# Background pacing of the convolution pipeline and wider reuse of stored low weight halves

A Trainium2 kernel in Tile, reviewed for correctness before it was run.

## The reference

~~~python
import math
import jax, jax.numpy as jnp
from jax import lax
import numpy as np
D_MODEL = 2048
BATCH = 1
SEQ = 2048
DEPTH = 1
D_MIX = D_MODEL
C_CONV = D_MIX // 2
HEAD_DIM = 64
N_HEADS = (D_MIX - C_CONV) // HEAD_DIM
N_KV = 2
GROUP = N_HEADS // N_KV
ATTN_W = N_HEADS * HEAD_DIM
KV_W = N_KV * HEAD_DIM
CONV_WIDTH = 31
WINDOW = 128
BLOCK = 128
LN_EPS = 1e-5
NEG_INF = -1e30
DEEPNORM_ALPHA = (2 * DEPTH) ** 0.25
DEEPNORM_BETA = (8 * DEPTH) ** -0.25
SPLIT_SIZES = (C_CONV, C_CONV, C_CONV, ATTN_W, KV_W, KV_W, ATTN_W)
D_IN = sum(SPLIT_SIZES)
SPLIT_POINTS = tuple(int(p) for p in np.cumsum(SPLIT_SIZES)[:-1])
kernel_name = "hybrid_conformer_conv_swa_sink_deepnorm"
def layer_norm(x, g, b):
    xf = x.astype(jnp.float32)
    mu = jnp.mean(xf, axis=-1, keepdims=True)
    var = jnp.mean(jnp.square(xf - mu), axis=-1, keepdims=True)
    y = (xf - mu) * lax.rsqrt(var + LN_EPS)
    return (y * g.astype(jnp.float32) + b.astype(jnp.float32)).astype(x.dtype)
def conformer_conv_branch(u_val, u_glu, conv_w, conv_b, ln_g, ln_b):
    h = u_val * jax.nn.sigmoid(u_glu)
    h = lax.conv_general_dilated(
        h, conv_w[:, None, :].astype(h.dtype), window_strides=(1,),
        padding=[(CONV_WIDTH - 1, 0)],
        dimension_numbers=("NWC", "WIO", "NWC"),
        feature_group_count=C_CONV) + conv_b
    h = layer_norm(h, ln_g, ln_b)
    return jax.nn.silu(h)
def swa_sink_attention(q, k, v, sinks):
    B, S, _ = q.shape
    nb = S // BLOCK
    q = q.reshape(B, nb, BLOCK, N_KV, GROUP, HEAD_DIM)
    k = k.reshape(B, nb, BLOCK, N_KV, HEAD_DIM)
    v = v.reshape(B, nb, BLOCK, N_KV, HEAD_DIM)
    pad = ((0, 0), (1, 0), (0, 0), (0, 0), (0, 0))
    kk = jnp.concatenate([jnp.pad(k, pad)[:, :-1], k], axis=2)
    vv = jnp.concatenate([jnp.pad(v, pad)[:, :-1], v], axis=2)
    scale = HEAD_DIM ** -0.5
    scores = jnp.einsum("bnqkgd,bnskd->bnkgqs", q, kk).astype(jnp.float32) * scale
    qi = jnp.arange(BLOCK)[:, None]
    si = jnp.arange(2 * BLOCK)[None, :]
    diff = qi + BLOCK - si
    band = (diff >= 0) & (diff < WINDOW)
    blk = jnp.arange(nb)[:, None, None]
    valid = band[None] & ((blk > 0) | (si >= BLOCK)[None])
    scores = jnp.where(valid[None, :, None, None], scores, NEG_INF)
    sink = sinks.astype(jnp.float32).reshape(1, 1, N_KV, GROUP, 1, 1)
    m = jnp.maximum(jnp.max(scores, axis=-1, keepdims=True), sink)
    p = jnp.exp(scores - m)
    denom = jnp.sum(p, axis=-1, keepdims=True) + jnp.exp(sink - m)
    probs = (p / denom).astype(vv.dtype)
    out = jnp.einsum("bnkgqs,bnskd->bnqkgd", probs, vv)
    return out.reshape(B, S, ATTN_W)
def hybrid_layer(x, w_in, b_in, conv_w, conv_b, conv_ln_g, conv_ln_b, sinks,
                 w_out, b_out, ln_g, ln_b):
    proj = jnp.einsum("bsd,de->bse", x, w_in) + b_in
    c_val, c_glu, c_gate, q, k, v, a_gate = jnp.split(proj, SPLIT_POINTS, axis=-1)
    y_conv = conformer_conv_branch(c_val, c_glu, conv_w, conv_b, conv_ln_g, conv_ln_b)
    y_conv = y_conv * jax.nn.silu(c_gate)
    y_attn = swa_sink_attention(q, k, v, sinks) * jax.nn.silu(a_gate)
    y = jnp.concatenate([y_conv, y_attn], axis=-1)
    y = jnp.einsum("bse,ed->bsd", y, w_out) + b_out
    return layer_norm(DEEPNORM_ALPHA * x + y, ln_g, ln_b)
def setup_inputs(seed: int = 0) -> dict:
    key = jax.random.key(seed)
    ks = jax.random.split(key, 12)
    f32 = jnp.float32
    x = jax.random.normal(ks[0], (BATCH, SEQ, D_MODEL), f32)
    w_in = jax.random.normal(ks[1], (DEPTH, D_MODEL, D_IN), f32) * D_MODEL ** -0.5
    b_in = jax.random.normal(ks[2], (DEPTH, D_IN), f32) * 0.02
    conv_w = jax.random.normal(ks[3], (DEPTH, CONV_WIDTH, C_CONV), f32) * CONV_WIDTH ** -0.5
    conv_b = jax.random.normal(ks[4], (DEPTH, C_CONV), f32) * 0.02
    conv_ln_g = 1.0 + 0.1 * jax.random.normal(ks[5], (DEPTH, C_CONV), f32)
    conv_ln_b = 0.02 * jax.random.normal(ks[6], (DEPTH, C_CONV), f32)
    sinks = 0.5 * jax.random.normal(ks[7], (DEPTH, N_HEADS), f32)
    w_out = (jax.random.normal(ks[8], (DEPTH, D_MIX, D_MODEL), f32)
             * D_MIX ** -0.5 * DEEPNORM_BETA)
    b_out = jax.random.normal(ks[9], (DEPTH, D_MODEL), f32) * 0.02
    ln_g = 1.0 + 0.1 * jax.random.normal(ks[10], (DEPTH, D_MODEL), f32)
    ln_b = 0.02 * jax.random.normal(ks[11], (DEPTH, D_MODEL), f32)
    return {"x": x, "w_in": w_in, "b_in": b_in, "conv_w": conv_w, "conv_b": conv_b,
            "conv_ln_g": conv_ln_g, "conv_ln_b": conv_ln_b, "sinks": sinks,
            "w_out": w_out, "b_out": b_out, "ln_g": ln_g, "ln_b": ln_b}
def reference(x, w_in, b_in, conv_w, conv_b, conv_ln_g, conv_ln_b, sinks,
              w_out, b_out, ln_g, ln_b):
    h = x
    for l in range(DEPTH):
        h = hybrid_layer(h, w_in[l], b_in[l], conv_w[l], conv_b[l], conv_ln_g[l],
                         conv_ln_b[l], sinks[l], w_out[l], b_out[l], ln_g[l], ln_b[l])
    return h
_drawn_inputs = setup_inputs
def setup_inputs(seed=0):
    import zlib
    import numpy as np
    out = dict(_drawn_inputs(seed))
    spreads = {}
    factors = {'b_in': 8.0,
     'conv_b': 8.0,
     'conv_ln_g': 3.658,
     'conv_ln_b': 8.0,
     'sinks': 8.0,
     'b_out': 3.325,
     'ln_b': 2.926}
    for name, (base, spread) in spreads.items():
        noise = np.random.default_rng([zlib.crc32(name.encode()), seed]).standard_normal(out[name].shape)
        drawn = base * np.exp(spread * noise) if base else spread * noise
        out[name] = __import__('jax').numpy.asarray(drawn.astype(out[name].dtype))
    for name, factor in factors.items():
        out[name] = (out[name] * factor).astype(out[name].dtype)
    return out
~~~

## The kernel before

This version passed the check below.

Parts that the change does not touch are left out, as marked.

~~~python
from collections import deque
import concourse.bass as bass
import concourse.tile as tile
from concourse import mybir
from concourse.masks import make_identity, make_lower_triangular, make_upper_triangular
from concourse._compat import with_exitstack
F32 = mybir.dt.float32
F32R = mybir.dt.float32r
I32 = mybir.dt.int32
U32 = mybir.dt.uint32
AF = mybir.ActivationFunctionType
ALU = mybir.AluOpType
AX = mybir.AxisListType
P = 128
S = 2048
D = 2048
CC = 1024
NH = 16
HD = 64
TAPS = 31
EPS = 1e-5
ALPHA = 2.0 ** 0.25
NEG = -1e30
SC = 512
NCH = S // SC
NB = SC // P
KT = D // P
NSLOT = 69
WARM = 10
STEP, SHARE = 5.44, 0.865
BESIDE = {"att_scores": 2.0, "att_transpose": 0.4, "att_values": 1.0}
PRODS = {"gate": (1, 2, 5, 6, 3, 7, 4), "out": (1, 2, 6, 5, 3, 7, 4)}
O_BIN, O_CW, O_CB, O_CG, O_CBE, O_SK = 0, 42, 42 + 248, 298, 306, 314
NCONST = 330
def col_tiles():
    order = [("k", 0), ("v", 0), ("cval", 0), ("cglu", 0)]
    order += [("q", j) for j in range(4)] + [("cval", 1), ("cglu", 1)] + [("q", j) for j in range(4, 8)]
    for j in range(2, 8):
        order += [("cval", j), ("cglu", j)]
    order += [("ag", j) for j in range(8)] + [("cgate", j) for j in range(8)]
    return order
class Metered:
    def __init__(self, engine):
        self.engine, self.us = engine, 0.0
    def __getattr__(self, op):
        f = getattr(self.engine, op)
        def call(**kw):
            t = kw["in_"] if op in ("tensor_reduce", "bn_stats", "bn_aggr") else kw["out"]
            n = 1
            for d in t.shape[1:]:
                n *= d
            self.us += 0.16 + n / 960 + (0.06 if op == "scalar_tensor_tensor" else 0.0)
            return f(**kw)
        return call
@with_exitstack
def hybrid_layer_kernel(ctx, tc, x, xT, w_first, w_in, w_out, consts, b_out, ln_g, ln_b, out):
    nc = tc.nc
    V, A, G, T = Metered(nc.vector), nc.scalar, nc.gpsimd, nc.tensor
    ORDER = col_tiles()
    const = ctx.enter_context(tc.tile_pool(name="const", bufs=1))
    slots = ctx.enter_context(tc.tile_pool(name="slots", bufs=NSLOT))
    wraw = ctx.enter_context(tc.tile_pool(name="wraw", bufs=3))
    wspl = ctx.enter_context(tc.tile_pool(name="wspl", bufs=3))
    hpool = ctx.enter_context(tc.tile_pool(name="hpool", bufs=3))
    small = ctx.enter_context(tc.tile_pool(name="small", bufs=4))
    dram = ctx.enter_context(tc.tile_pool(name="dram", bufs=1, space=bass.MemoryType.DRAM))
    ps_acc = ctx.enter_context(tc.tile_pool(name="ps_acc", bufs=2, space=bass.MemoryType.PSUM))
    ps_cv = ctx.enter_context(tc.tile_pool(name="ps_cv", bufs=2, space=bass.MemoryType.PSUM))
    ps_sc = ctx.enter_context(tc.tile_pool(name="ps_sc", bufs=1, space=bass.MemoryType.PSUM))
    ps_pt = ctx.enter_context(tc.tile_pool(name="ps_pt", bufs=1, space=bass.MemoryType.PSUM))
    ps_pv = ctx.enter_context(tc.tile_pool(name="ps_pv", bufs=1, space=bass.MemoryType.PSUM))
    queue = []
    def dma(out, in_):
        if queue:
            with tc.issue_after(queue.pop()):
                queue.append(nc.sync.dma_start(out=out, in_=in_).ins)
        else:
            queue.append(nc.sync.dma_start(out=out, in_=in_).ins)
    def slot(name, dt=F32):
        return slots.tile([P, 512], dt, tag="slot", name=name)
    def acc_bank(name):
        return ps_acc.tile([P, 512], F32, tag="acc", name=name)
    def cv_bank(name):
        return ps_cv.tile([P, 512], F32, tag="cv", name=name)
    def left_banks(name):
        return [f(f"{name}_{i}") for i, f in enumerate((acc_bank, acc_bank, cv_bank, cv_bank))]
    def score_banks(name):
        sc = ps_sc.tile([P, 2, 512], F32, tag="sc", name=f"{name}_s")
        return [sc[:, 0, :], sc[:, 1, :]]
    def right_banks(name):
        return score_banks(name) + [ps_pt.tile([P, 512], F32, tag="pt", name=f"{name}_t"),
                                    ps_pv.tile([P, 512], F32, tag="pv", name=f"{name}_v")]
    cst = const.tile([P, NCONST], F32, name="cst")
    ident = const.tile([P, P], F32, name="ident")
    make_identity(nc, ident)
    m_le = const.tile([P, P], F32, name="m_le")
    make_upper_triangular(nc, m_le, val=1.0, diag=True)
    m_gt = const.tile([P, P], F32, name="m_gt")
    make_lower_triangular(nc, m_gt, val=1.0, diag=False)
    m_jgt = const.tile([P, P], F32, name="m_jgt")
    make_upper_triangular(nc, m_jgt, val=1.0, diag=False)
    ones = const.tile([P, P], F32R, name="ones")
    G.memset(ones.bitcast(F32), 1.0 / CC)
    nk = const.tile([P, 3], F32, name="nk")
    for k, val in enumerate((-1.25, 1.875, 1.5)):
        G.memset(nk[:, k:k + 1], val)
    negc = const.tile([P, 1], F32, name="negc")
    G.memset(negc, NEG)
    ks = [const.tile([P, 5 * P], F32R, name=f"ks{kv}") for kv in range(2)]
    kl = [const.tile([P, 5 * P], F32R, name=f"kl{kv}") for kv in range(2)]
# ... lines 111 to 114 left out
    vt = const.tile([P, 5, 2, P], F32R, name="vt")
# ... lines 116 to 124 left out
    def rsqrt_steps(v, y, tmp):
        st = [
            lambda: V.tensor_scalar(out=tmp.bitcast(I32), in0=v.bitcast(I32), scalar1=1, scalar2=None,
                                    op0=ALU.logical_shift_right),
            lambda: V.tensor_scalar(out=y.bitcast(I32), in0=tmp.bitcast(I32), scalar1=-1, scalar2=1597463007,
                                    op0=ALU.mult, op1=ALU.add),
        ]
        for _ in range(3):
            st += [
                lambda: V.tensor_tensor(out=tmp, in0=v, in1=y, op=ALU.mult),
                lambda: V.tensor_tensor(out=tmp, in0=tmp, in1=y, op=ALU.mult),
                lambda: V.tensor_scalar(out=tmp, in0=tmp, scalar1=-0.5, scalar2=1.5, op0=ALU.mult, op1=ALU.add),
                lambda: V.tensor_tensor(out=y, in0=y, in1=tmp, op=ALU.mult),
            ]
        return st
    def half_silu_parts(src, scale, bias, name):
        u, t = slot(name + "u"), slot(name + "t")
        A.activation(out=u, in_=src, func=AF.Identity, scale=scale, bias=bias)
        A.activation(out=t, in_=src, func=AF.Tanh, scale=scale, bias=bias)
        return u, t
    def silu_mul(dst, u, t):
        V.scalar_tensor_tensor(out=dst, in0=t, scalar=1.0, in1=u, op0=ALU.add, op1=ALU.mult)
    xraw = {}
    xs = {}
    yr = {}
    yraw = {}
    yc = {}
    tq = deque()
    cq = deque()
    later = []
    st = {}
    def run_bg(n=None):
        if n is None:
            us = STEP + sum(BESIDE.get(f.__name__, 0.0) for f, *_ in att.get(st["n"], []))
            st["spare"] = min(st.get("spare", 0.0), 1.0) + us * SHARE
        while n or n is None:
            was = V.us
            if n is None and was - st.get("seen", 0.0) > st["spare"]:
                break
            if tq:
                tq.popleft()()
            else:
                next(convs)
                if n is None and V.us == was:
                    break
            n = n and n - 1
        if n is None:
            st["spare"] -= V.us - st.get("seen", 0.0)
            st["seen"] = V.us
    half = const.tile([P, 42 + 16], F32, name="half")
    nsink = const.tile([P, 16], F32, name="nsink")
    def load_consts():
        dma(out=cst, in_=consts)
        V.tensor_scalar(out=half[:, 0:42], in0=cst[:, O_BIN:O_BIN + 42], scalar1=0.5, scalar2=None, op0=ALU.mult)
        V.tensor_scalar(out=half[:, 42:58], in0=cst[:, O_CG:O_CG + 16], scalar1=0.5, scalar2=None, op0=ALU.mult)
# ... lines 180 to 189 left out
    hd = [dram.tile([P, 30 + S], F32, tag=f"hd{j}", name=f"hd{j}") for j in range(8)]
    def load_h(c, j):
        h = hpool.tile([P, SC + 30], F32, tag="h", name=f"h{c}_{j}")
        dma(out=h, in_=hd[j][:, c * SC:c * SC + SC + 30])
        return h
    def conv_pump():
        ahead = None
        while True:
            if not (ahead or cq):
                yield
                continue
            if not ahead:
                ahead = (*cq[0], load_h(*cq.popleft()))
                n = st["n"]
                while st["n"] < n + 2:
                    yield
            c, j, h = ahead
            ahead = (*cq[0], load_h(*cq.popleft())) if cq else None
            acc = cv_bank(f"cv{c}_{j}")
            a = st["conv", c, j] = slot(f"conv{c}_{j}")
            for t in range(TAPS):
                w, x_ = cst[:, O_CW + j * TAPS + t:O_CW + j * TAPS + t + 1], h[:, t:t + SC]
                if t == 0:
                    V.tensor_scalar(out=acc, in0=x_, scalar1=w, scalar2=cst[:, O_CB + j:O_CB + j + 1],
                                    op0=ALU.mult, op1=ALU.add)
                else:
                    V.scalar_tensor_tensor(out=a if t == TAPS - 1 else acc, in0=x_, scalar=w, in1=acc,
                                           op0=ALU.mult, op1=ALU.add)
                yield
            if j:
                s = slot(f"csum{c}_{j}")
                G.tensor_tensor(out=s, in0=st["csum"], in1=a, op=ALU.add)
                a = s
            st["csum"] = a
            if j == 7:
                split_sum("csplit", a, f"cs{c}")
                later.append((st["n"] + 3, lambda c=c: conv_mean(c)))
    convs = conv_pump()
    def split_sum(key, src, name):
        hi, lo = st[key] = slot(name + "h", F32R), slot(name + "l", F32R)
        copy(hi, src)
        lo_part(V, lo, src, hi)
    def mean_bcast(key, name):
        hi, lo = st.pop(key)
        ps = cv_bank(name)
        T.matmul(ps, ones, hi, start=True, stop=False)
        T.matmul(ps, ones, lo, start=False, stop=True)
        return ps
    def conv_mean(c):
        ps = mean_bcast("csplit", f"mu{c}")
        mu = slot(f"mus{c}")
        copy(mu, ps)
        def sub(j):
            def f():
                a = st["conv", c, j]
                V.tensor_tensor(out=a, in0=a, in1=mu, op=ALU.subtract)
                q = slot(f"sq{c}_{j}")
                A.activation(out=q, in_=a, func=AF.Square)
                if j == 0:
                    st["vsum"] = q
                else:
                    s = slot(f"vsum{c}_{j}")
                    G.tensor_tensor(out=s, in0=st["vsum"], in1=q, op=ALU.add)
                    st["vsum"] = s
                if j == 7:
                    split_sum("vsplit", st["vsum"], f"vs{c}")
                    later.append((st["n"] + 3, lambda: conv_var(c)))
            return f
        tq.extend(sub(j) for j in range(8))
    def conv_var(c):
        ps = mean_bcast("vsplit", f"var{c}")
        v, y, tmp = slot(f"v{c}"), slot(f"rstd{c}"), slot(f"nt{c}")
        V.tensor_scalar(out=v, in0=ps, scalar1=EPS, scalar2=None, op0=ALU.add)
        tq.extend(rsqrt_steps(v, y, tmp))
        def fin(j):
            def f():
                a = st.pop(("conv", c, j))
                V.tensor_tensor(out=a, in0=a, in1=y, op=ALU.mult)
                u, t = half_silu_parts(a, half[:, 42 + j:43 + j], half[:, 50 + j:51 + j], f"cn{c}_{j}")
                silu_mul(u, u, t)
                store_later(od[c, 8 + j], u, 5)
            return f
        tq.extend(fin(j) for j in range(8))
    def att_scores(c, r, b):
        sc = ps_sc.tile([P, 4, 256], F32, tag="sc", name=f"sc{c}_{r}_{b}")
        for kv in range(2):
            for i in range(2):
# ... lines 277 to 282 left out
        copy(p3, sc[:, :, P:256])
        if c == 0 and b == 0:
            V.copy_predicated(out=p3, mask=bc(m_jgt).bitcast(U32), data=negc.unsqueeze(2).broadcast_to([P, 4, P]))
        else:
            V.copy_predicated(out=p3, mask=bc(m_jgt).bitcast(U32), data=sc[:, :, 0:P])
        sm = small.tile([P, 5, 4], F32, tag="sm", name=f"sm{c}_{r}_{b}")
        V.tensor_reduce(out=sm[:, 0, :], in_=p3, op=ALU.max, axis=AX.X)
        V.scalar_tensor_tensor(out=sm[:, 1, :], in0=sm[:, 0, :], scalar=-(HD ** -0.5), in1=nsink[:, 4 * r:4 * r + 4],
                               op0=ALU.mult, op1=ALU.min)
        V.tensor_tensor(out=sm[:, 2, :], in0=sm[:, 1, :], in1=cst[:, O_SK + 4 * r:O_SK + 4 * r + 4], op=ALU.add)
        for u in range(4):
# ... lines 294 to 301 left out
    def att_transpose(c, r, b):
        pr = st.pop(("p", r, b))
        pt = ps_pt.tile([P, 4, P], F32, tag="pt", name=f"pt{c}_{r}_{b}")
# ... lines 305 to 307 left out
        for n, m in (("c", m_le), ("u", m_gt)):
# ... lines 309 to 312 left out
            lo_part(G, lo, raw, hi)
            res.append((hi, lo))
        st["pm", r, b] = res
    def att_values(c, r, b):
        res = st.pop(("pm", r, b))
        pv = ps_pv.tile([P, 2, 256], F32, tag="pv", name=f"pv{c}_{r}_{b}")
        for kv in range(2):
            mv = slice(kv * 256, kv * 256 + 256)
            mm = []
            for n, (hi, lo) in enumerate(res):
                v = vt[:, b + 1 - n]
                mm.append((pv[:, kv, :], v[:, kv, :], hi[:, mv]))
                mm.append((pv[0:HD, kv, :], v[:, kv, 0:HD], lo[:, mv]))
            mm = [mm[0], mm[1], mm[3], mm[2]]
            for n, (o, l, m) in enumerate(mm):
                T.matmul(o, l, m, start=(n == 0), stop=(n == len(mm) - 1))
        o = small.tile([P, 2, P], F32, tag="o", name=f"o{c}_{r}_{b}")
        cols = slice(b * P, (b + 1) * P)
# ... lines 331 to 343 left out
    def evac_in(c, t, kind, j, ps):
        b1, bh = bin_col(t), half[:, t:t + 1]
        if kind == "cval":
            u = st["u"] = slot(f"gu{c}_{j}")
            A.activation(out=u, in_=ps, func=AF.Identity, scale=0.5, bias=bh)
        elif kind == "cglu":
            g = slot(f"gt{c}_{j}")
            A.activation(out=g, in_=ps, func=AF.Tanh, scale=0.5, bias=bh)
            u = st["u"]
            silu_mul(u, u, g)
            store_later(hd[j][:, 30 + c * SC:30 + c * SC + SC], u)
            later.append((st["n"] + 3, lambda: cq.append((c, j))))
        elif kind == "k":
            for kv in range(2):
                rows = slice(kv * HD, (kv + 1) * HD)
                for dst in (rows, slice((1 - kv) * HD, (2 - kv) * HD)):
                    A.activation(out=ks[kv][dst, P:5 * P], in_=ps[rows], func=AF.Identity, bias=b1[rows])
                V.scalar_tensor_tensor(out=kl[kv][rows, P:5 * P], in0=ps[rows], scalar=b1[rows],
                                       in1=ks[kv][rows, P:5 * P].bitcast(F32), op0=ALU.add, op1=ALU.subtract)
        elif kind == "q":
            st["q", j] = [slot(f"q{kv}_{c}_{j}", F32R) for kv in range(2)]
            for kv in range(2):
# ... lines 366 to 370 left out
        elif kind == "v":
            raw = slot(f"vraw{c}")
            A.activation(out=raw, in_=ps, func=AF.Identity, bias=b1)
            pt = ps_pt.tile([P, 4, P], F32, tag="pt", name=f"vT{c}")
# ... lines 375 to 392 left out
    def z_done(c, s, d, spill=False):
        z = st["z", c, s, d] = st.pop(("zx", c, s, d))
        if ("bn", c, s) not in st:
            st["bn", c, s] = small.tile([P, 4, 6], F32, tag="bn", name=f"bn{c}_{s}", bufs=16)
        V.bn_stats(out=st["bn", c, s][:, d, :], in_=z)
        if spill:
            t = zd[c, s, d] = dram.tile([P, 512], F32, tag=f"zd{c}_{s}_{d}", name=f"zd{c}_{s}_{d}")
# ... lines 400 to 406 left out
    def evac_out(blk, i, dp, tp):
        ps = st["banks", dp][tp]
        c11, c12, c21, c22 = (2 * blk, tp, dp), (2 * blk, tp, dp + 2), (2 * blk + 1, tp, dp), (2 * blk + 1, tp, dp + 2)
        if i == 1:
            u = st["U", dp, tp] = slot(f"U{blk}_{dp}_{tp}")
            copy(u, ps)
            add(st["zx", *c11], ps)
        elif i == 2:
            add(st["zx", *c11], ps)
            z_done(*c11, spill=True)
        elif i == 6:
            add(st["U", dp, tp], ps)
            add(st["zx", *c12], st["U", dp, tp])
        elif i == 7:
            u = st["U", dp, tp]
            add(u, ps)
            add(st["zx", *c22], u)
            z_done(*c22)
        elif i == 4:
            add(st["zx", *c21], ps)
            z_done(*c21)
        elif i == 5:
            add(st["zx", *c12], ps)
            add(st["zx", *c22], ps)
        else:
            add(st["zx", *c12], ps)
            z_done(*c12)
    def evac_gate(blk, i, dp, tp, ps):
        j = dp * 4 + tp
        if i in (1, 5):
            t = st["U" if i == 1 else "W", j] = slot(f"g{i}_{blk}_{j}")
            copy(t, ps)
            return
# ... lines 440 to 448 left out
        if i == 7:
            w = st.pop(("W", j))
            add(w, u)
            gate_done(2 * blk + 1, 8 + j, w)
        elif i == 4:
            gate_done(2 * blk + 1, j, st.pop(("U", j)))
    def gate_done(c, e, z):
# ... lines 456 to 460 left out
        def f():
            silu_mul(z, z, t)
            V.tensor_tensor(out=z, in0=z, in1=o, op=ALU.mult)
            store_y(c, e, z)
        later.append((st["n"] + 1, f))
    NEW = {1: ((0, 0),), 6: ((0, 2),), 5: ((1, 2),), 7: ((1, 0),)}
    yd = {(c, e): dram.tile([P, 512], F32, tag=f"y{c}_{e}", name=f"yd{c}_{e}") for c in range(NCH) for e in range(16)}
    od = {(c, e): dram.tile([P, 512], F32, tag=f"o{c}_{e}", name=f"od{c}_{e}") for c in range(NCH) for e in range(16)}
    zd = {}
    def store_later(dst, src, wait=2):
        later.append((st["n"] + wait, lambda: dma(out=dst, in_=src)))
    def store_y(c, e, t):
        store_later(yd[c, e], t, 3)
    TAKES = {"out": {1: ((0, 0),), 2: ((0, 8),), 6: ((1, 0), (1, 8), (0, 0)), 7: ((0, 0), (1, 0)), 4: ((1, 8),),
# ... lines 475 to 477 left out
    OPS = {"out": {6: (ALU.add, ALU.subtract), 7: (ALU.subtract,), 5: (ALU.add,), 3: (ALU.add, ALU.subtract)},
           "gate": {5: (ALU.add,), 6: (ALU.subtract,), 3: (ALU.subtract,), 7: (ALU.subtract,)}}
    def load_y(what, blk, i, k):
        r = yraw[what, blk, i, k] = []
        for h, e in TAKES[what][i]:
            t = slot(f"yr{what}{blk}_{i}_{k}_{len(r)}")
            dma(out=t, in_=yd[2 * blk + h, e + k] if what == "out" else xT[2 * blk + h, e + k])
            r.append(t)
    def gen_y(what, blk, i, k):
        t, *more = yraw.pop((what, blk, i, k))
        if i == 3:
            more.append(st.pop(("S", k)))
        if what == "gate" and i == 6:
            t, more = st["S", k], [t]
        for op, b in zip(OPS[what].get(i, ()), more):
            V.tensor_tensor(out=t, in0=t, in1=b, op=op)
        if i == 5:
            st["S", k] = t
        hi, lo = yc[what, blk, i, k] = [slot(f"y{x}{what}{blk}_{i}_{k}", F32R) for x in "hl"]
        copy(hi, t)
        lo_part(V, lo, t, hi)
    pieces = [(what, dp, p) for what in ("gate", "out") for dp in range(2) for p in range(4)]
    tsum = {(i, *q): dram.tile([P, 1024], F32, tag=f"T{i}_{q}", name=f"T{i}_{q[0]}{q[1]}_{q[2]}")
            for i in (5, 6, 7, 4) for q in pieces}
    olo = {(i, *q): dram.tile([P, 1024], F32, tag=f"O{i}_{q}", name=f"O{i}_{q[0]}{q[1]}_{q[2]}")
           for i in range(1, 8) for q in pieces if q[2] % 2 == 0}
    wlo = {n: dram.tile([P, 1024], F32, tag=f"wlo{n}", name=f"wlo{n}") for n in range(8, 44)}
    def quarter(what, dp, p, a, b):
        if what == "out":
            return [(slice(0, 1024), w_out[dp + 2 * b, p + 4 * a])]
        return [(slice(t * 256, t * 256 + 256), w_in[22 + 8 * b + 4 * dp + t, a][:, p * 256:p * 256 + 256])
                for t in range(4)]
    def tsum_load(what, dp, p, kk):
        w = slice(kk * 512, kk * 512 + 512)
        b = st["tb", what, dp, p, kk] = [slot(f"tb{what}{dp}_{p}_{kk}_{n}") for n in range(4)]
        for t, (u, v) in zip(b, ((0, 0), (0, 1), (1, 0), (1, 1))):
            for cols, src in quarter(what, dp, p, u, v):
                if what == "out":
                    dma(out=t, in_=src[:, w])
                elif w.start <= cols.start < w.stop:
                    dma(out=t[:, cols.start - w.start:cols.stop - w.start], in_=src)
    def tsum_part(what, dp, p, kk, i):
        w = slice(kk * 512, kk * 512 + 512)
        b11, b12, b21, b22 = st["tb", what, dp, p, kk]
        t = {1: b11, 2: b21, 3: b22, 5: b11, 7: b12, 6: b22, 4: b21}[i]
        ab = {5: (b12, b11), 7: (b22, b12), 6: (b22, b11), 4: (b21, b22)}.get(i)
        if ab:
            G.tensor_tensor(out=t, in0=ab[0], in1=ab[1], op=ALU.subtract)
            store_later(tsum[i, what, dp, p][:, w], t, 4)
        if p % 2 == 0:
            hi, lo = slot(f"th{what}{dp}_{p}_{kk}_{i}", F32R), slot(f"tl{what}{dp}_{p}_{kk}_{i}", F32R)
            copy(hi, t)
            lo_part(G, lo, t, hi)
            store_later(olo[i, what, dp, p][:, w], lo.bitcast(F32), 4)
        if i == 4:
            st.pop(("tb", what, dp, p, kk))
    def norm_small(c, ss):
        n = len(ss)
        mv = small.tile([P, 4, 2], F32, tag="mv", name=f"mv{c}_{ss[0]}")
        w = small.tile([P, 4, 4], F32, tag="w", name=f"w{c}_{ss[0]}")
        for k, s in enumerate(ss):
            V.bn_aggr(out=mv[:, k, :], in_=st["bn", c, s])
        V.tensor_scalar(out=w[:, 0, 0:n], in0=mv[:, 0:n, 1], scalar1=EPS, scalar2=None, op0=ALU.add)
        for f in rsqrt_steps(w[:, 0, 0:n], w[:, 1, 0:n], w[:, 2, 0:n]):
            f()
        for k, s in enumerate(ss):
            st["nrm", c, s] = (mv[:, k, 0:1], w[:, 1, k:k + 1], w[:, 3, k:k + 1])
        if c == 2:
            V.scalar_tensor_tensor(out=w[:, 3, 0:n], in0=mv[:, 0:n, 0], scalar=-1.0, in1=w[:, 1, 0:n],
                                   op0=ALU.mult, op1=ALU.mult)
# ... lines 548 to 562 left out
    def out_norm(c):
# ... lines 564 to 569 left out
        def fin(n):
            def f():
                if n + 2 < 16:
                    d, s = units[n + 2]
                    load_z(c, s, d)
                if n < 16:
                    d, s = units[n]
                    if s == 0 and d < 3:
                        load_gb(c, d + 1)
                    norm_unit(c, s, d)
                    later.append((st["n"] + 4, lambda: store(c, s, d)))
            return f
        return [first] + [fin(n) for n in range(16)]
    PER = 52
    steps = []
    for c in range(NCH):
        steps += [("first", c, p) for p in range(8)]
        steps += [("in", c, t, *ORDER[t], hf) for t in range(4, 22) for hf in range(2)]
        steps += [("last", c, p) for p in range(8)]
    OUT0 = len(steps)
    prods = [(what, blk, i) for what in ("gate", "out") for blk in range(2) for i in PRODS[what]]
    steps += [(*q, dp, p) for q in prods for dp in range(2) for p in range(4)]
    TAIL = len(steps) - 4
    strassen = ("gate", "out")
    raws, splits, los = {}, {}, {}
    def w_src(n):
        s = steps[n]
        whole = slice(0, 1024)
        if s[0] == "first":
            return [(whole, w_first[s[2]])]
        if s[0] == "in":
            return [(whole, w_in[s[2] - 4, s[5]])]
        if s[0] == "last":
            p = s[2]
            return [(slice(t * 256, t * 256 + 256), w_in[18 + t, p // 4][:, p % 4 * 256:p % 4 * 256 + 256])
                    for t in range(4)]
        what, _, i, dp, p = s
        if i in (1, 2, 3):
            return quarter(what, dp, p, i != 1, i == 3)
        return [(whole, tsum[i, what, dp, p])]
    def load_w(n, parts=1):
        if n >= len(steps) or n in raws or n > TAIL:
            return
        t = raws[n] = wraw.tile([P, 1024], F32, tag="raw", name=f"wr{n}")
        for cols, src in w_src(n):
            for i in range(parts):
                w = slice(i * 1024 // parts, (i + 1) * 1024 // parts) if parts > 1 else cols
                dma(out=t[:, w], in_=src[:, w] if parts > 1 else src)
                yield
    def has_lo(n):
        kind = steps[n][0]
        return n >= PER if kind == "in" else kind in strassen and steps[n][4] % 2 == 0
    def lo_src(n):
        s = steps[n]
        return olo[s[2], s[0], s[3], s[4]] if s[0] in strassen else wlo[n % PER]
    def load_lo(n):
        if PER <= n <= TAIL and n not in los and has_lo(n):
            t = los[n] = wspl.tile([P, 1024], F32R, tag="wl", name=f"wl{n}")
            dma(out=t.bitcast(F32), in_=lo_src(n))
    def split_w(n, parts=1):
        if n > TAIL or n in splits:
            return
        t = raws[n]
        hi = wspl.tile([P, 1024], F32R, tag="wh", name=f"wh{n}")
        lo = los[n] if has_lo(n) else wspl.tile([P, 1024], F32R, tag="wl", name=f"wl{n}")
        for i in range(parts):
            w = slice(i * 1024 // parts, (i + 1) * 1024 // parts)
            copy(hi[:, w], t[:, w])
            if not has_lo(n):
                lo_part(V if n < 8 else G, lo[:, w], t[:, w], hi[:, w])
        los[n] = lo
        splits[n] = ((hi[:, 0:512], hi[:, 512:1024]), (lo[:, 0:512], lo[:, 512:1024]))
    def tail_w(n):
        raw, hi, lo = ([slot(f"w{x}{n}_{i}", F32 if x == "r" else F32R) for i in range(2)] for x in "rhl")
        src = w_src(n)[0][1]
        for i in range(2):
# ... lines 646 to 650 left out
        def split():
            for r, h, l in zip(raw, hi, lo):
                copy(h, r)
                if not has_lo(n):
                    lo_part(G, l, r, h)
        st["tailw", n] = split
    att = {}
    def at(n, *what):
        att.setdefault(n, []).append(what)
    for c in range(NCH):
        base = c * PER
        for m in range(16):
            for k, f in enumerate((att_scores, att_transpose, att_values)):
                at(base + 13 + 3 * m // 2 + (0, 3, 6)[k], f, c, m // 4, m % 4)
        for p in range(8):
            for k in (2 * p, 2 * p + 1):
                if c + 1 < NCH:
                    at(base + 45 + p, load_x, c + 1, k)
                    at(base + 46 + p, split_x, c + 1, k)
                elif p < 4:
                    at(base + 46 + p, load_y, *prods[0], k)
                    at(base + 47 + p, gen_y, *prods[0], k)
# ... lines 673 to 678 left out
    for m, q in enumerate(prods[1:]):
        for k in range(8):
            at(OUT0 + 8 * m + k - (k > 0), load_y, *q, k)
            at(OUT0 + 8 * m + k, gen_y, *q, k)
    ps = None
    def mm3(o, lh, ll, mh, ml, start, stop):
# ... lines 685 to 687 left out
    def out_mm(n, tps):
        what, blk, i, dp, p = steps[n]
        hi, lo = splits[n]
        for kk in range(2):
            yh, yl = yc[what, blk, i, 2 * p + kk]
            for tp in tps:
                cols = slice(tp * P, (tp + 1) * P)
                mm3(st["banks", dp][tp], yh[:, cols], yl[:, cols], hi[kk], lo[kk],
                    p == 0 and kk == 0, p == 3 and kk == 1)
    def gate_mm(n, tps):
        what, blk, i, dp, p = steps[n]
        for tp in tps:
            for kk in range(2):
                yh, yl = yc[what, blk, i, 2 * p + kk]
                h, l = (w[tp // 2][:, tp % 2 * 256 + kk * P:tp % 2 * 256 + kk * P + P] for w in splits[n])
                mm3(st["banks", dp][tp], h, l, yh, yl, p == 0 and kk == 0, p == 3 and kk == 1)
    def gate_banks(name):
        n = st["turn"] = (st.get("turn", -1) + 1) % 3
        def side(k):
            return (score_banks(f"{name}{k}") if k == 0 else
                    [ps_pt.tile([P, 512], F32, tag="pt", name=f"{name}_t"),
                     ps_pv.tile([P, 512], F32, tag="pv", name=f"{name}_v")] if k == 1 else
# ... lines 710 to 718 left out
    def tail_norm(c, s):
        mv = small.tile([P, 2], F32, tag="tmv", name=f"tmv{s}")
        w = small.tile([P, 8], F32, tag="tw", name=f"tw{s}")
# ... lines 722 to 745 left out
        for d in (2, 3):
            if d == 2 and s == 3:
                V.scalar_tensor_tensor(out=z[d], in0=z[d], scalar=y2, in1=st["b", d], op0=ALU.mult, op1=ALU.add)
                continue
# ... lines 750 to 770 left out
    zero = small.tile([P, 30], F32, tag="zero", name="zero", bufs=1)
# ... lines 772 to 775 left out
    for n, s in enumerate(steps):
        st["n"] = n
        c = s[1]
        for when, f in later:
            if when <= n:
                f()
        later[:] = [x for x in later if x[0] > n]
        if c == 0 and s[0] == "first":
            i = s[2]
            if i < 7:
# ... lines 786 to 792 left out
            if i == 7:
                list(load_w(n + 3))
                split_w(n + 1)
                split_w(n + 2)
        else:
            list(load_w(n + 3))
            load_lo(n + 2)
            split_w(n + 2)
        if n in wlo:
            dma(out=wlo[n], in_=los[n].bitcast(F32))
        for f, *args in att.get(n, []):
            f(*args)
        if s[0] in ("first", "last"):
            p = s[2]
            hi, lo = splits[n]
            if p == 0 and s[0] == "first":
                st["acc"] = [acc_bank(f"in{c}_{i}") for i in range(2)] + score_banks(f"in{c}")
            elif p == 0:
                st["acc"] = right_banks(f"in{c}l")
            for t in range(4):
                for kk in range(2):
                    k = 2 * p + kk
                    xh, xl = xs[c, k]
                    if s[0] == "first":
                        h, l = (w[kk][:, t * P:(t + 1) * P] for w in (hi, lo))
                    else:
                        h, l = (w[t // 2][:, t % 2 * 256 + kk * P:t % 2 * 256 + kk * P + P] for w in (hi, lo))
                    mm3(st["acc"][t], h, l, xh, xl, k == 0, k == KT - 1)
            if p == 7 and s[0] == "first":
                for t in range(4):
                    evac_in(c, t, *ORDER[t], st["acc"][t])
            elif p == 7:
                for t in range(4):
                    evac_in(c, 22 + t, *ORDER[22 + t], st["acc"][t])
            if p == 4 and s[0] == "first":
                for t in (*ks, *kl):
                    copy(t[:, 0:P], t[:, 4 * P:5 * P].bitcast(F32))
                copy(vt[:, 0], vt[:, 4].bitcast(F32))
        elif s[0] == "in":
            _, c, t, kind, j, hf = s
            hi, lo = splits[n]
            if hf == 0:
                ps = acc_bank(f"in{c}_{t}")
            for k in range(8):
                xh, xl = xs[c, hf * 8 + k]
                cols = slice(k % 4 * P, (k % 4 + 1) * P)
                mm3(ps, hi[k // 4][:, cols], lo[k // 4][:, cols], xh, xl, hf == 0 and k == 0, hf == 1 and k == 7)
            if hf == 1:
                evac_in(c, t, kind, j, ps)
        elif s[0] == "gate":
            _, blk, i, dp, p = s
            if p == 0:
# ... lines 845 to 849 left out
            if p == 3:
                for tp in range(2):
                    evac_gate(blk, i, dp, tp, st["banks", dp][tp])
                late = [(evac_gate, blk, i, dp, tp, st["banks", dp][tp]) for tp in (2, 3)]
        else:
            _, blk, i, dp, p = s
            if i == 1 and dp == 0 and p == 0 and blk == 0:
                assert not cq and not tq
            if p == 0:
                st["banks", dp] = (left_banks if dp else right_banks)(f"out{blk}_{i}_{dp}")
            for h, d in NEW.get(i, ()):
                if p == 0:
                    st["bo", d] = bcast_row(b_out, dp + d, f"bo{blk}_{i}_{dp}_{d}")
                else:
                    scale_xn(2 * blk + h, p - 1, dp + d, st["bo", d])
                load_xn(2 * blk + h, p, dp + d)
            tail = n >= TAIL
            if not tail:
                out_mm(n, range(4))
            for f, *args in late:
                f(*args)
            late = []
            if p == 3 and not tail:
                late = [(scale_xn, 2 * blk + h, 3, dp + d, st["bo", d]) for h, d in NEW.get(i, ())]
                late += [(evac_out, blk, i, dp, tp) for tp in range(4)]
            if dp == 0 and p == 0:
                if i == 7:
                    tq.extend(out_norm(2 * blk))
                elif i == 1 and blk == 1:
                    tq.extend(out_norm(1))
            if i == 4 and dp == 0:
                for q in range(2):
                    add(st["zx", 2 * blk + 1, p, q], st.pop(("U", q, p)))
            if TAIL - 6 <= n < TAIL - 3:
                tail_w(n + 7)
            if TAIL - 3 <= n < TAIL:
                st["tailw", n + 4]()
                if n == TAIL - 1:
                    tail_gb()
            if n == len(steps) - 1:
                run_bg(len(tq))
                for _, f in later:
                    f()
                later.clear()
                tail_banks()
                for tp in range(4):
                    for m in range(TAIL, TAIL + 4):
                        out_mm(m, (tp,))
                    evac_out(blk, i, dp, tp)
                    tail_norm(3, tp)
        if n < len(steps) - 1:
            run_bg()
        if n < TAIL:
            raws.pop(n, None)
            splits.pop(n, None)
            los.pop(n, None)
            if s[0] == "last":
                for kk in range(2):
                    xs.pop((c, 2 * s[2] + kk))
            elif s[0] in strassen and dp:
                for kk in range(2):
                    yc.pop((s[0], blk, i, 2 * p + kk))
    for _, f in later:
        f()
_ARRAYS = ["x", "xT", "w_first", "w_in", "w_out", "consts", "b_out", "ln_g", "ln_b"]
def _layout(i):
    import numpy as np
    x = i["x"][0]
    xT = x.T.reshape(KT, P, NCH, SC).transpose(2, 0, 1, 3)
    def head_pair(base, j):
        return list(range(base + 64 * j, base + 64 * j + 64)) + list(range(base + 64 * (j + 8), base + 64 * (j + 8) + 64))
    start = {"cval": 0, "cglu": 1024, "cgate": 2048, "k": 4096, "v": 4224}
    cols = []
    for kind, j in col_tiles():
        if kind in ("q", "ag"):
            cols += head_pair(3072 if kind == "q" else 4352, j)
        else:
            cols += list(range(start[kind] + P * j, start[kind] + P * (j + 1)))
    cols = np.array(cols)
    w = i["w_in"][0][:, cols]
# ... lines 930 to 947 left out
def kernel(**inputs):
# ... lines 949 to 956 left out
    for name in _ARRAYS:
        a = _np.ascontiguousarray(data[name])
        arrays[f"in_{name}_dram"] = a
        args.append(nc.dram_tensor(f"in_{name}_dram", a.shape, _mybir.dt.from_np(a.dtype), kind="ExternalInput").ap())
    o = nc.dram_tensor("out_0_dram", (S, D), _mybir.dt.float32, kind="ExternalOutput").ap()
# ... lines 962 to 966 left out
~~~

## The change

The low halves of all 52 projection weight tiles are now kept in DRAM during the first chunk and loaded back for later chunks, and the last two output products load every low half, so GpSimd recomputes fewer of them. Background convolution work gets a fixed number of items per step during the projection phase: 4 beside attention and 5 elsewhere. The gate and output phases keep the Vector time meter, with a share of 0.88. The two layer-norm broadcasts of the convolution branch wait 5 steps instead of 3, so the tensor engine does not stall on their inputs.

~~~diff
--- before.py
+++ after.py
@@ -26,10 +26,9 @@
 NB = SC // P
 KT = D // P
 NSLOT = 69
 WARM = 10
-STEP, SHARE = 5.44, 0.865
-BESIDE = {"att_scores": 2.0, "att_transpose": 0.4, "att_values": 1.0}
+STEP, SHARE = 5.44, 0.88
 PRODS = {"gate": (1, 2, 5, 6, 3, 7, 4), "out": (1, 2, 6, 5, 3, 7, 4)}
 O_BIN, O_CW, O_CB, O_CG, O_CBE, O_SK = 0, 42, 42 + 248, 298, 306, 314
 NCONST = 330
 def col_tiles():
@@ -154,10 +153,9 @@
     later = []
     st = {}
     def run_bg(n=None):
         if n is None:
-            us = STEP + sum(BESIDE.get(f.__name__, 0.0) for f, *_ in att.get(st["n"], []))
-            st["spare"] = min(st.get("spare", 0.0), 1.0) + us * SHARE
+            st["spare"] = min(st.get("spare", 0.0), 1.0) + STEP * SHARE
         while n or n is None:
             was = V.us
             if n is None and was - st.get("seen", 0.0) > st["spare"]:
                 break
@@ -222,9 +220,9 @@
                 a = s
             st["csum"] = a
             if j == 7:
                 split_sum("csplit", a, f"cs{c}")
-                later.append((st["n"] + 3, lambda c=c: conv_mean(c)))
+                later.append((st["n"] + 5, lambda c=c: conv_mean(c)))
     convs = conv_pump()
     def split_sum(key, src, name):
         hi, lo = st[key] = slot(name + "h", F32R), slot(name + "l", F32R)
         copy(hi, src)
@@ -252,9 +250,9 @@
                     G.tensor_tensor(out=s, in0=st["vsum"], in1=q, op=ALU.add)
                     st["vsum"] = s
                 if j == 7:
                     split_sum("vsplit", st["vsum"], f"vs{c}")
-                    later.append((st["n"] + 3, lambda: conv_var(c)))
+                    later.append((st["n"] + 5, lambda: conv_var(c)))
             return f
         tq.extend(sub(j) for j in range(8))
     def conv_var(c):
         ps = mean_bcast("vsplit", f"var{c}")
@@ -499,10 +497,10 @@
     pieces = [(what, dp, p) for what in ("gate", "out") for dp in range(2) for p in range(4)]
     tsum = {(i, *q): dram.tile([P, 1024], F32, tag=f"T{i}_{q}", name=f"T{i}_{q[0]}{q[1]}_{q[2]}")
             for i in (5, 6, 7, 4) for q in pieces}
     olo = {(i, *q): dram.tile([P, 1024], F32, tag=f"O{i}_{q}", name=f"O{i}_{q[0]}{q[1]}_{q[2]}")
-           for i in range(1, 8) for q in pieces if q[2] % 2 == 0}
-    wlo = {n: dram.tile([P, 1024], F32, tag=f"wlo{n}", name=f"wlo{n}") for n in range(8, 44)}
+           for i in range(1, 8) for q in pieces if q[2] % 2 == 0 or q[0] == "out" and i in (7, 4)}
+    wlo = {n: dram.tile([P, 1024], F32, tag=f"wlo{n}", name=f"wlo{n}") for n in range(52)}
     def quarter(what, dp, p, a, b):
         if what == "out":
             return [(slice(0, 1024), w_out[dp + 2 * b, p + 4 * a])]
         return [(slice(t * 256, t * 256 + 256), w_in[22 + 8 * b + 4 * dp + t, a][:, p * 256:p * 256 + 256])
@@ -523,9 +521,9 @@
         ab = {5: (b12, b11), 7: (b22, b12), 6: (b22, b11), 4: (b21, b22)}.get(i)
         if ab:
             G.tensor_tensor(out=t, in0=ab[0], in1=ab[1], op=ALU.subtract)
             store_later(tsum[i, what, dp, p][:, w], t, 4)
-        if p % 2 == 0:
+        if (i, what, dp, p) in olo:
             hi, lo = slot(f"th{what}{dp}_{p}_{kk}_{i}", F32R), slot(f"tl{what}{dp}_{p}_{kk}_{i}", F32R)
             copy(hi, t)
             lo_part(G, lo, t, hi)
             store_later(olo[i, what, dp, p][:, w], lo.bitcast(F32), 4)
@@ -589,8 +587,9 @@
     OUT0 = len(steps)
     prods = [(what, blk, i) for what in ("gate", "out") for blk in range(2) for i in PRODS[what]]
     steps += [(*q, dp, p) for q in prods for dp in range(2) for p in range(4)]
     TAIL = len(steps) - 4
+    LAST = len(steps) - 16
     strassen = ("gate", "out")
     raws, splits, los = {}, {}, {}
     def w_src(n):
         s = steps[n]
@@ -616,10 +615,9 @@
                 w = slice(i * 1024 // parts, (i + 1) * 1024 // parts) if parts > 1 else cols
                 dma(out=t[:, w], in_=src[:, w] if parts > 1 else src)
                 yield
     def has_lo(n):
-        kind = steps[n][0]
-        return n >= PER if kind == "in" else kind in strassen and steps[n][4] % 2 == 0
+        return n >= PER and (steps[n][0] not in strassen or steps[n][4] % 2 == 0 or n >= LAST)
     def lo_src(n):
         s = steps[n]
         return olo[s[2], s[0], s[3], s[4]] if s[0] in strassen else wlo[n % PER]
     def load_lo(n):
@@ -896,9 +894,12 @@
                     for m in range(TAIL, TAIL + 4):
                         out_mm(m, (tp,))
                     evac_out(blk, i, dp, tp)
                     tail_norm(3, tp)
-        if n < len(steps) - 1:
+        if n < OUT0:
+            run_bg(4 if 13 <= n % PER < 42 else 5)
+            st["seen"] = V.us
+        elif n < len(steps) - 1:
             run_bg()
         if n < TAIL:
             raws.pop(n, None)
             splits.pop(n, None)
~~~

## The check

The check is the build for the chip, then a run in the instruction-level simulator with its race detector on. The run must end, and the outputs must be finite and agree with the reference within bounds. The ways it can end:

A. it passes
B. a data race: two accesses to the same memory (SBUF, PSUM or DRAM) that nothing orders, a PSUM bank conflict among them
C. a semaphore race: a wait that different increments can meet, or an increment or clear that is not ordered with a wait and can change what the wait sees
D. deadlock or hang: instructions wait on each other for ever, whether the build finds the cycle, the simulator stops, or the run times out
E. NaN or inf turns up in an output or on the way
F. wrong values: finite, but they differ from the reference by more than the check allows
G. a read of memory that was never written or still holds another tile's data, or an access out of bounds
H. the build refuses the kernel: no space, an operand or instruction that the hardware rules do not allow, or a check of the builder such as low-precision accumulation
I. the chip stops the program with an error

## The review, before the run

**Weight low halves: safe.** `has_lo` is false for every `n < PER`, so chunk 0 computes all its low halves. `dma(out=wlo[n], in_=los[n].bitcast(F32))` stores each one before `los.pop(n, None)`. The first reload, `load_lo(52)` at step 50, reads `wlo[0]`, written at step 0. `w_src` for "first", "in" and "last" does not depend on the chunk, so `wlo[n % PER]` matches. `LAST = len(steps) - 16` covers exactly `out`, blk 1, i = 7 and 4, and `olo` now holds every p for those.

**PSUM: safe while gating.** A convolution holds one `cv` bank and `mean_bcast` takes the second. `left_banks` claims both only in the output phase.

**Slots: tight.** Longer life of `csplit` and `vsplit`, plus the new `th`/`tl` tiles for odd p, push on 69 slots. Even-p pieces already carried more such tiles, but the margin cannot be proved from the visible lines.

**Background work against its readers: least trusted.** `fin` stores with `store_later(od[c, 8 + j], u, 5)`, and `gate_done` multiplies by `o`, loaded from `od[c, e]`. Only trace order puts the store first. The `assert not cq and not tq` comes later, at the first output step.

Projection phase, counted exactly:
- Each chunk supplies 29·4 + 23·5 = 231 items. It needs 8·31 taps + 8 + 14 + 8 = 278.
- In chunk 0, convolutions become available at steps 10, 22, 34, 38, 42 and 46, then two at 54. Early items idle, and convolution (0,3) starts at step 45.
- From step 45 to 207 there are 35 + 3·231 = 728 items. They finish chunk 0, chunk 1, the taps of chunk 2, and 17 taps of (3,0).
- `conv_mean(2)` falls at 209, after OUT0 = 208. Left over are 231 taps of chunk 3 and the normalisation of chunks 2 and 3.

Gate phase, by the meter:
- The budget is 5.44·0.88 = 4.787 us per step, foreground included. A tap costs 0.753 us.
- Foreground per step is one `lo_part(V, ...)` at 0.693, plus one `gen_y` operation for i = 5, 6, 3 and 7. Each `gate_done` closure adds 1.447 us.
- The evacuation adds are taken as one per tile for i = 2, 6, 4 and two for i = 3, 7. Those with a PSUM operand belong on Vector, since the Trainium skill's "PSUM — Partial Sum Buffer" says GpSimd cannot touch PSUM.
- Spare time per product is then about 32.8, 17.3, 20.0, 23.1, 11.7, 10.1, 14.3 us for blk 0, and 25.6, 17.3, 20.0, 23.1, 11.7 us for the first five of blk 1.
- Finishing the taps (174 us) plus chunk 2's normalisation (28 us) takes about 202 us, reached near OUT0+82.
- `conv_mean(3)` then runs near +87 and its subtractions end near +89. With the 5-step wait, `conv_var(3)` comes near +94, and the 14 rsqrt steps last until about +99. The first `fin` comes near +102 and its store near +107.

The reader is earlier. For blk 1, i = 7 occupies OUT0+96 to +103, and its dp = 0 evacuation at +99 calls `gate_done(2 * blk + 1, 8 + j, w)`, which loads `od[3, 8]`. That is about eight steps before its store is traced, so the load reads a DRAM tile nothing has written. Meeting the deadline needs the taps done by about +74, roughly 27 us sooner. The rise in SHARE gives about 6 us, and the two longer waits cost 4 steps. The queues drain near +107, so the assert at +112 would not catch it.

The uncertainty lies in the omitted evacuation lines and in the engines behind `add` and `copy`; about 15% less foreground would meet the deadline.

**Other deadlines: safe.** Chunk 1 finishes near step 157. Chunk 2 finishes near OUT0+13 and is needed at about +91.

**Numerics.** The split arithmetic is unchanged.

Chances: A 0.28, B 0.01, C 0.01, D 0.17, E 0.07, F 0.02, G 0.38, H 0.05, I 0.01.
Forecast: G.

## The result

The version produced NaN or inf.

~~~text
NonfiniteError: od3_8_257 has 65536 nan elements, 100%
~~~

## The repair

A later version passed the same check. Against the failing version:

~~~diff
--- before.py
+++ after.py
@@ -21,19 +21,19 @@
 EPS = 1e-5
 ALPHA = 2.0 ** 0.25
 NEG = -1e30
 SC = 512
 NCH = S // SC
 NB = SC // P
 KT = D // P
 NSLOT = 69
 WARM = 10
-STEP, SHARE = 5.44, 0.88
+STEP, SHARE = 5.44, 0.92
 PRODS = {"gate": (1, 2, 5, 6, 3, 7, 4), "out": (1, 2, 6, 5, 3, 7, 4)}
 O_BIN, O_CW, O_CB, O_CG, O_CBE, O_SK = 0, 42, 42 + 248, 298, 306, 314
 NCONST = 330
 def col_tiles():
     order = [("k", 0), ("v", 0), ("cval", 0), ("cglu", 0)]
     order += [("q", j) for j in range(4)] + [("cval", 1), ("cglu", 1)] + [("q", j) for j in range(4, 8)]
     for j in range(2, 8):
         order += [("cval", j), ("cglu", j)]
     order += [("ag", j) for j in range(8)] + [("cgate", j) for j in range(8)]
@@ -215,19 +215,19 @@
                                            op0=ALU.mult, op1=ALU.add)
                 yield
             if j:
                 s = slot(f"csum{c}_{j}")
                 G.tensor_tensor(out=s, in0=st["csum"], in1=a, op=ALU.add)
                 a = s
             st["csum"] = a
             if j == 7:
                 split_sum("csplit", a, f"cs{c}")
-                later.append((st["n"] + 5, lambda c=c: conv_mean(c)))
+                later.append((st["n"] + 4, lambda c=c: conv_mean(c)))
     convs = conv_pump()
     def split_sum(key, src, name):
         hi, lo = st[key] = slot(name + "h", F32R), slot(name + "l", F32R)
         copy(hi, src)
         lo_part(V, lo, src, hi)
     def mean_bcast(key, name):
         hi, lo = st.pop(key)
         ps = cv_bank(name)
         T.matmul(ps, ones, hi, start=True, stop=False)
@@ -245,19 +245,19 @@
                 A.activation(out=q, in_=a, func=AF.Square)
                 if j == 0:
                     st["vsum"] = q
                 else:
                     s = slot(f"vsum{c}_{j}")
                     G.tensor_tensor(out=s, in0=st["vsum"], in1=q, op=ALU.add)
                     st["vsum"] = s
                 if j == 7:
                     split_sum("vsplit", st["vsum"], f"vs{c}")
-                    later.append((st["n"] + 5, lambda: conv_var(c)))
+                    later.append((st["n"] + 4, lambda: conv_var(c)))
             return f
         tq.extend(sub(j) for j in range(8))
     def conv_var(c):
         ps = mean_bcast("vsplit", f"var{c}")
         v, y, tmp = slot(f"v{c}"), slot(f"rstd{c}"), slot(f"nt{c}")
         V.tensor_scalar(out=v, in0=ps, scalar1=EPS, scalar2=None, op0=ALU.add)
         tq.extend(rsqrt_steps(v, y, tmp))
         def fin(j):
             def f():
~~~

## Which parts matter

Each of these was run through the same check:

- only the part of the repair at lines 30 to 30 (from `STEP, SHARE = 5.44, 0.88`) of the failing version: produced NaN or inf, as before
- only the part of the repair at lines 224 to 224 (from `later.append((st["n"] + 5, lambda c=c: conv_mean(c)))`) of the failing version: produced NaN or inf, as before
- only the part of the repair at lines 254 to 254 (from `later.append((st["n"] + 5, lambda: conv_var(c)))`) of the failing version: produced NaN or inf, as before
- the repair without its part at lines 30 to 30 (from `STEP, SHARE = 5.44, 0.88`) of the failing version: produced NaN or inf, as before
- the repair without its part at lines 224 to 224 (from `later.append((st["n"] + 5, lambda c=c: conv_mean(c)))`) of the failing version: passed the check
- the repair without its part at lines 254 to 254 (from `later.append((st["n"] + 5, lambda: conv_var(c)))`) of the failing version: passed the check

## Why

The fault is a read of `od[3, 8]` traced before the write that fills it. The normalised convolution tile of chunk 3 is stored by `store_later(od[c, 8 + j], u, 5)`. It is consumed when the gate product calls `gate_done(2 * blk + 1, 8 + j, w)`. No printed line makes the second wait for the first; the store comes first only if background work has kept pace.

**Deadline.** OUT0 is 4·52 = 208. Gate blk 1, i = 7 is product 12, at OUT0+96 to +103. Its first evacuation (dp 0, p 3) is at +99, with j = 0 and so e = 8. `later` entries are flushed at the top of a step, so `fin(0)` of chunk 3 must run by +94 for its store to be traced before that read.

**Work left.** The fixed counts `run_bg(4 if 13 <= n % PER < 42 else 5)` give 231 items per chunk against 278 needed. From step 45, where convolution (0,3) starts, to step 207 there are 728 items. They reach only 17 taps into (3,0), so 231 taps and the normalisation of chunks 2 and 3 remain at OUT0.

**Chain.** After OUT0 the meter allows 5.44·0.88 = 4.787 us per step, foreground included. After the last tap come `st["n"] + 5` to `conv_mean`, eight subtractions, `st["n"] + 5` to `conv_var`, the rsqrt steps, `fin(0)` and 5 more steps. For chunk 3 the pump has nothing else to do in those two waits. `min(st.get("spare", 0.0), 1.0)` discards nearly all of the idle budget, so each wait step costs about a step of the deadline.

**Message.** `od` tiles are 128·512 = 65536 elements, each with its own tag. The simulator fills unwritten memory with NaN, so a load of `od[3, 8]` before its store finds every element NaN: `od3_8_257 has 65536 nan elements, 100%`. The DMA that loads `o` is in the omitted lines 456 to 460, so this step is inferred.

**Repair.** Raising SHARE to 0.92 adds 0.04·5.44 = 0.218 us per step, about 20 us by +94. The waits of 4 save one step each. The runs decide which matter:
- SHARE alone fails, and so does either wait alone.
- Both waits at 4 without SHARE fail.
- SHARE with either single wait at 4 passes.

So within this repair SHARE is necessary, one saved step beside it is enough to pass, and the second is spare margin. SHARE is used only by `run_bg()` without a count, which runs only from OUT0 on. That places the fault in the gate or output phase.

The repair cures this program: the store is now traced first. It is not a structural cure, because the order still rests on a time meter. A guard in `gate_done` that refuses to load an `od` tile whose store has not been traced would make a late schedule fail at build (not run).

The low-half changes (`wlo`, `olo`, `has_lo`, `LAST`) and the fixed item counts stay in the passing version. The low halves are therefore not wrong in themselves, but no run separates them: the new odd-p pieces in `tsum_part` add `copy` calls, and the engine behind `copy` is not printed, so a small share in the late schedule is not excluded. The fixed counts set the backlog without being wrong alone.

**Not settled:** how the blame divides between the fixed counts and the waits, since waits of 3 with SHARE 0.88 were not run; how many other `od` tiles were also read early; and the exact step at which the store was traced.

## On a chip

It would do harm: the program order is the same on a chip, so the load would take whatever bytes lay in that DRAM tile and multiply them into the gated values of chunk 3, giving wrong output rows with no error to be expected. This rests on the code; what those bytes would hold on a chip is not shown, and they need not be NaN.

## The review in hindsight

The review named the cause and the tile but chose the wrong letter. It traced the first read of `od[3, 8]` to OUT0+99 and estimated its store near +107. It also saw that the assert could not help.

The statement "so the load reads a DRAM tile nothing has written" was right; the step that went wrong was filing it under G without asking how that read would be reported. The code answers half of this: the `od` tiles lie in a DRAM pool, and `od[3, 8]` had not been written. The tile never held another tile's bytes. It held only the NaN with which the simulator fills unwritten memory, and the check reported a non-finite tile. E got 0.07 where it should have had most of G's weight.

The size of the miss was not measured. The estimate of about eight steps is consistent with a repair that adds roughly 20 us of budget and needs one saved wait step beside it. The 0.28 left for a pass came from omitted evacuation lines, which is fair.

## What to carry to other kernels

When background work is paced by a meter or an item count, find each consumer's fixed step and work back through every delay to the latest step at which the producer may run. Recompute that deadline whenever a rate or a wait changes, since here no single constant of the repair was enough. Nothing ordered the store before the read except tracing order, so an assertion at an unrelated later step proves nothing about it. In this simulator, an early read of a DRAM tile that nothing had written came out as an all-NaN tile.
